# A change to a kernel

A Trainium2 kernel in Tile. Each change is traced through the code before it is run; then its result is given, and at the end why.

## The inputs

From the reference program:

~~~python
D_MODEL = 1024
BATCH = 1
SEQ = 512
DEPTH = 2
DEC_BATCH = 8
DEC_SEQ = 4
PAST_LEN = 512
PAGE_SIZE = 128
N_A_LAYERS = DEPTH // 2
N_B_LAYERS = DEPTH - N_A_LAYERS
HEAD_DIM = 64
RWKV_HEADS = D_MODEL // HEAD_DIM
DECAY_LORA = 64
AAA_LORA = 64
MV_LORA = 32
GN_EPS = 64e-5
RMS_EPS = 1e-6
ATT_HEADS = D_MODEL // HEAD_DIM
ATT_WIDTH = ATT_HEADS * HEAD_DIM
WINDOWS = (128, 512, 2048)
DILATIONS = (1, 4, 16)
N_GROUPS = len(WINDOWS)
ATT_SCALE = HEAD_DIM ** -0.5
ROPE_THETA = 10000.0
NEG_INF = -1e30
kernel_name = 'yoco_rwkv7_dilated_swa_step'
~~~

The reference program's inputs, by name, type and shape:

~~~text
x_prompt: float32 [1, 512, 1024]
x_sample: float32 [8, 4, 1024]
state_wkv: float32 [1, 8, 16, 64, 64]
state_shift: float32 [1, 8, 1024]
cache_kv_g0: float32 [8, 128, 2, 16, 64]
cache_kv_g1: float32 [8, 512, 2, 16, 64]
cache_kv_g2: float32 [8, 512, 2, 16, 64]
a_ln: float32 [1, 1024]
a_mu: float32 [1, 6, 1024]
a_w_in: float32 [1, 4, 1024, 1024]
a_w0: float32 [1, 1024]
a_w_lora_a: float32 [1, 1024, 64]
a_w_lora_b: float32 [1, 64, 1024]
a_a0: float32 [1, 1024]
a_a_lora_a: float32 [1, 1024, 64]
a_a_lora_b: float32 [1, 64, 1024]
a_v0: float32 [0, 1024]
a_v_lora_a: float32 [0, 1024, 32]
a_v_lora_b: float32 [0, 32, 1024]
a_k_k: float32 [1, 1024]
a_k_a: float32 [1, 1024]
a_r_k: float32 [1, 16, 64]
a_gn_w: float32 [1, 1024]
a_gn_b: float32 [1, 1024]
a_w_out: float32 [1, 1024, 1024]
kv_ln: float32 [1024]
w_kv: float32 [1024, 6144]
b_ln: float32 [1, 1024]
b_w_in: float32 [1, 1024, 4096]
b_w_out: float32 [1, 1024, 1024]
final_ln: float32 [1024]
~~~

## The kernel

This version passes the check below. Parts that the changes do not touch are left out, as marked.

~~~python
import numpy as np
import concourse.bass as bass
import concourse.tile as tile
from concourse import mybir
from contextlib import ExitStack
F32 = mybir.dt.float32
F32R = mybir.dt.float32r
AF = mybir.ActivationFunctionType
ALU = mybir.AluOpType
AX = mybir.AxisListType
PSUM = bass.MemoryType.PSUM
DRAM = bass.MemoryType.DRAM
P = 128
D = 1024
KT = 8
NP_ = 512
NS = 32
NT = NP_ + NS
HALF = ((0, 256), (256, 288))
H = 16
L = 64
NH = 9
NV = 3
NZ = 2
NM = 2
NB = 10
NX = 8
NRH = 5
NPT = 2
NPTB = 2
ENG = dict(ue="ss", xk="gvgvgggv", xr="vvvvvgvv", xv="ggvgggvv", xz="gggvgvvg", kp="v", al="v", rh="v", bk="g",
           w="ss", mv="vv", uv="gg", bt="s", kt="v", pr="s", ak="s", yc="s", ye="v", bo="gg", w1="ssss", tt="s")
NPU = 2
NPD = 2
BOTH = (0, 4, 5, 6, 7, 8, 11, 12, 16, 19, 21, 22, 23, 25, 26)
NQ = 4
NPC = 2
PLANB = """K00 Q01 K02 V01 Q00 s00 Q02 k00 K01 s01 x00 V00 K10 Q10 s10 K11 K12 Q11 Q12 s11 x10 V02 t00 t01 t02
# ... lines 39 to 46 left out
NBH = 8
NQK = 12
NVK = 6
NCV = 3
NDB = 2
NSB = 2
NPB = 1
NMB = 2
ENGB = dict(pt="vs", vtok="s", nat="s")
NCH = 8
NR = 2
PLAN = """H0 K0 K1 H1 H2 H3 H4 H5 K2 H6 H7 K3 K4 K5 K6 K7 X3 r0 r7 N a0 r1 a1 b0 e0 b1 e1 T0
X2 r2 r3 a3 r4 a2 r6 r5 X0 v1 v3 v0 b3 e3 M0 P0 F0 F1 F2 v2 C0 C1 b2 o1 F3 C2 C3 M1
P1 F4 F5 C4 e2 F6 C5 v4 F7 o0 C6 a5 T1 b5 o2 e5 a4 v5 M3 P3 F12 F13 C12 C7 b4 e4 T2 M2
P2 a6 b6 e6 F14 F15 o5 C13 C14 v6 a7 C15 F8 F9 F10 o4 C8 C9 F11 C10 b7 e7 M5 v7 P5 M4 P4 F16
# ... lines 62 to 65 left out
GN_EPS = 64e-5
RMS_EPS = 1e-6
DEC = 0.6065306597126334
NEG = -1e30
(P_ALN, P_MU, P_W0, P_A0, P_KK, P_KA, P_RK, P_GW, P_GB, P_KVLN, P_BLN, P_FLN) = (
    0, 1, 7, 8, 9, 10, 11, 12, 13, 14, 15, 16)
NPRM = 17
MU_R, MU_K, MU_V, MU_Z, MU_W, MU_A = 1, 2, 3, 4, 5, 6
class Kern:
    def __init__(self, tc, I, O, dbg=None, stop=None):
        self.tc, self.nc, self.I, self.O = tc, tc.nc, I, O
        self.dbg_fn = dbg
        self.stop = stop
    def dbg(self, name, ap):
        if self.dbg_fn is not None:
            self.dbg_fn(self.nc, name, ap)
    def bpair(self, name):
        t = self.bp.tile([P, 2 * NT], F32R, name=name, tag="B")
        return t[:, 0:NT], t[:, NT:2 * NT]
    def H_(self, name, dt=F32, wide=False):
        t = self.hp.tile([P, 560], dt, name=name, tag="H")
        return t if wide else t[:, 0:NT]
    def eng(self, op, i=0):
        e = ENG[op] if op in ENG else ENGB[op]
        e = e[i % len(e)]
        return {"v": self.nc.vector, "g": self.nc.gpsimd, "s": self.nc.scalar}[e]
    def mv_(self, op, out, in_, i=0):
        e = self.eng(op, i)
        (e.copy if e is self.nc.scalar else e.tensor_copy)(out, in_)
    def common(self, ctx):
        tc, nc = self.tc, self.nc
        self.cp = ctx.enter_context(tc.tile_pool(name="const", bufs=1))
        self.ident = self.cp.tile([P, P], F32, name="ident")
        nc.sync.dma_start(out=self.ident, in_=self.I["cst"][:, 0:P])
        self.prm = self.cp.tile([P, NPRM, KT], F32, name="prm")
        nc.scalar.dma_start(out=self.prm, in_=self.I["prm"])
        self.ones = self.cp.tile([P, P], F32, name="ones")
        nc.vector.memset(self.ones, 1.0)
        self.epsr = self.cp.tile([P, 3], F32, name="epsr")
# ... lines 105 to 108 left out
        self.hid = self.cp.tile([P, NT], F32, name="hid")
        self.dp = ctx.enter_context(tc.tile_pool(name="dscr", bufs=1, space=DRAM))
        self.wst = ctx.enter_context(tc.tile_pool(name="wst", bufs=2))
        self.bp = ctx.enter_context(tc.tile_pool(name="ba", bufs=NB))
        self.whl = ctx.enter_context(tc.tile_pool(name="whl", bufs=2))
    def load_w(self, src, gain=None):
        nc = self.nc
        st = self.wst.tile([P, KT, P], F32, name="wst", tag="wst")
        nc.sync.dma_start(out=st, in_=src)
        hi = self.whl.tile([P, KT, P], F32R, name="whi", tag="whi")
        lo = self.whl.tile([P, KT, P], F32R, name="wlo", tag="wlo")
# ... lines 120 to 129 left out
    def dense(self, w, xs, evac, both=False):
        nc = self.nc
        hi, lo = w
        def mm(ps, hf, kt):
            c0, n = HALF[hf]
            xh, xl = xs[kt]
            for i, (a, x) in enumerate(((hi, xh), (hi, xl), (lo, xh))):
                nc.tensor.matmul(ps[:, :n], lhsT=a[:, kt, :], rhs=x[:, c0:c0 + n], start=(kt == 0 and i == 0),
                                 stop=(kt == KT - 1 and i == 2))
        for hfs in (((0, 1),) if both else ((0,), (1,))):
            ps = {hf: self.pd.tile([P, 512], F32, name="dps", tag="d") for hf in hfs}
# ... lines 141 to 146 left out
    def split(self, src, name, eng=None):
        nc = self.nc
        hi, lo = self.xpair(name)
        nc.scalar.copy(hi, src)
        (eng or nc.vector).tensor_tensor(lo, src, hi.bitcast(F32), op=ALU.subtract)
        return hi, lo
    def sq_add(self, tot, x, kt, tmp, halves=False):
        for c0, n in HALF if halves else ((0, NT),):
            c = slice(c0, c0 + n)
            if kt == 0:
                self.nc.scalar.activation(tot[:, c], x[:, c], AF.Square)
            else:
                self.nc.scalar.activation(tmp[:, c], x[:, c], AF.Square)
                self.nc.vector.tensor_tensor(tot[:, c], tot[:, c], tmp[:, c], op=ALU.add)
    def rms(self, sq, psum, sp):
        nc = self.nc
        ps = psum("rsum")
        r = sp.tile([P, 6], F32, name="rtok", tag="sst", bufs=4)
# ... lines 165 to 178 left out
    def layer_a(self):
        tc, nc, I, O, prm = self.tc, self.nc, self.I, self.O, self.prm
        with ExitStack() as ctx:
            cp = ctx.enter_context(tc.tile_pool(name="ca", bufs=1))
            self.hp = ctx.enter_context(tc.tile_pool(name="ha", bufs=NH))
            rp = ctx.enter_context(tc.tile_pool(name="ra", bufs=NRH))
            bp = self.bp
            xp = ctx.enter_context(tc.tile_pool(name="xa", bufs=NX))
            mp = ctx.enter_context(tc.tile_pool(name="ma", bufs=NM))
            zp = ctx.enter_context(tc.tile_pool(name="za", bufs=NZ))
            np_ = ctx.enter_context(tc.tile_pool(name="na", bufs=8))
            vp = ctx.enter_context(tc.tile_pool(name="va", bufs=NV))
            sp = ctx.enter_context(tc.tile_pool(name="sa", bufs=2))
            tp = ctx.enter_context(tc.tile_pool(name="ta", bufs=1))
            self.pd = ctx.enter_context(tc.tile_pool(name="pd", bufs=NPD, space=PSUM))
            pt = ctx.enter_context(tc.tile_pool(name="pt", bufs=NPT, space=PSUM))
            pu = ctx.enter_context(tc.tile_pool(name="pu", bufs=NPU, space=PSUM))
            pc = ctx.enter_context(tc.tile_pool(name="pc", bufs=NPC, space=PSUM))
            H_ = self.H_
            sl, sv, su, sy = self.sl, self.sv, self.su, self.sy
            scr = {n: self.dp.tile([8, P, NT], F32, name="scr_" + n) for n in "krbcm"}
            rows = [self.dp.tile([4, NP_] if i else [16, NT], F32, name=f"rows{i}") for i in range(5)]
            at = [self.dp.tile([32, 64, 64], F32, name=f"at{g}") for g in range(4)]
            tt = [self.dp.tile([32, 64, 64], F32, name=f"tt{g}") for g in range(4)]
            sa = self.dp.tile([8, 8, 16, 64], F32, name="sas")
            def B_(name):
                return bp.tile([P, 2 * NT], F32, name=name, tag="B")
            def xpair(name):
                t = xp.tile([P, 2 * NT], F32R, name=name, tag="X")
                return t[:, 0:NT], t[:, NT:2 * NT]
            self.xpair = xpair
            def pv(i, kt):
                return prm[:, i, kt:kt + 1]
            def T8(n):
                return pt.tile([P, 512], F32, name=n, tag="t")
            G8 = T8
            def U8(n):
                return pu.tile([P, 512], F32, name=n, tag="u")
            def C8(n):
                return pc.tile([P, 512], F32, name=n, tag="c")
            def R_(name):
                return rp.tile([P, NT], F32, name=name, tag="R")
            def M_(name):
                return mp.tile([P, NT], F32, name=name, tag="M")
# ... lines 223 to 227 left out
            ss = cp.tile([P, KT, 8], F32, name="ss")
            nc.gpsimd.dma_start(out=ss, in_=I["ssT"])
            sel = cp.tile([P, 8, 16], F32, name="sel")
            nc.gpsimd.dma_start(out=sel, in_=I["cst"][:, 512:640])
            msk = cp.tile([P, 2, 64], F32, name="msk")
            nc.gpsimd.dma_start(out=msk, in_=I["cst"][:, 128:256])
            cblk = cp.tile([P, P], F32, name="cblk")
            nc.gpsimd.dma_start(out=cblk, in_=I["cst"][:, 256:384])
            bones = cp.tile([P, P], F32, name="bones")
            nc.gpsimd.dma_start(out=bones, in_=I["cst"][:, 384:512])
            hid = self.hid
            pr2 = cp.tile([P, 5, KT], F32, name="pr2")
# ... lines 240 to 243 left out
            omu = cp.tile([P, 6, KT], F32, name="omu")
            nc.vector.tensor_scalar(omu, prm[:, P_MU:P_MU + 6], -1.0, 1.0, op0=ALU.mult, op1=ALU.add)
            d0 = cp.tile([P, 520], F32, name="d0")
            nc.gpsimd.memset(d0, 1.0)
            nc.gpsimd.memset(d0.rearrange("p (a b) -> p a b", b=65)[:, :, 0:1], 0.0)
            plp = cp.tile([P, 8, 8], F32, name="plp")
            pls = cp.tile([P, 8, 40], F32, name="pls")
# ... lines 251 to 254 left out
            sh = cp.tile([P, KT, 9], F32, name="sh")
            xn = [None] * KT
            def norm(kt):
                t = xn[kt] = np_.tile([P, 560], F32, name="xn", tag="N")
                nc.gpsimd.memset(t[:, 0:1], 0.0)
                nc.gpsimd.tensor_copy(t[:, 513:521], ss[:, kt, :])
                for d, c, n, r in ((1, 0, NP_, bcs[0]), (521, NP_, NS, bcs[1])):
                    nc.vector.scalar_tensor_tensor(t[:, d:d + n], xt[kt][:, c:c + n], pv(P_ALN, kt), r,
                                                   op0=ALU.mult, op1=ALU.mult)
                nc.gpsimd.tensor_copy(sh[:, kt, 0:1], t[:, 512:513])
                nc.gpsimd.tensor_copy(sh[:, kt, 1:9], t[:, 545:553])
            def mix(s, kt, new=M_):
                m = new("mix")
                o = omu[:, s - P_MU, kt:kt + 1]
                nc.scalar.mul(m[:, 0:NP_], xn[kt][:, 1:513], o)
                nc.scalar.mul(m[:, NP_:NT], xn[kt][:, 521:553], o)
                nc.vector.scalar_tensor_tensor(m[:, 0:NP_], xn[kt][:, 0:NP_], pv(s, kt), m[:, 0:NP_],
                                               op0=ALU.mult, op1=ALU.add)
                nc.vector.scalar_tensor_tensor(m[:, NP_:NT], xn[kt][:, 513:545], pv(s, kt), m[:, NP_:NT],
                                               op0=ALU.mult, op1=ALU.add)
                return m
            def mixes(s):
                return [self.split(mix(s, kt), "x", self.eng("xr", kt)) for kt in range(KT)]
            W = I["wa"]
            def proj(u, xs, t):
                def evac(hf, c0, n, ps):
                    self.mv_("pr", t[:, c0:c0 + n], ps)
                self.dense(self.load_w(W[u]), xs, evac, both=u in BOTH)
                return t
            def inv_rows(d):
                n = d.shape[0] * d.shape[1] // P
                v = d.rearrange("r n -> (r n)").rearrange("(p m) -> p m", p=P)
                t = sp.tile([P, 68], F32, name="rinv", tag="rinv", bufs=1)[:, 0:n]
                nc.sync.dma_start(out=t, in_=v)
                nc.vector.reciprocal(t, t)
                nc.sync.dma_start(out=v, in_=t)
            def row_bc(j, p):
                r = rows[j]
                t = H_("rowb")[:, 0:r.shape[1]]
                for h in range(2):
                    i = 2 * p + h if j == 0 else 2 * (p % 2) + h
                    nc.sync.dma_start(out=t[64 * h:64 * h + 64], in_=r[i:i + 1, :].to_broadcast([64, r.shape[1]]))
                return t
# ... lines 298 to 304 left out
            def kproj(p):
                t = H_("kT")
                def evac(hf, c0, n, ps):
                    self.mv_("kt", t[:, c0:c0 + n], ps)
                    sq = sp.tile([P, 288], F32, name="sqk", tag="sqk")
                    nc.scalar.activation(sq[:, :n], ps, AF.Square, scale=pv(P_KK, p))
                    nc.tensor.matmul(ssp[hf][0:16, :n], lhsT=sel[:, p, :], rhs=sq[:, :n],
                                     start=(p == 0), stop=(p == 7))
# ... lines 313 to 333 left out
            def key_norms():
                rs = H_("rs")[0:16]
                for hf, (c0, n) in enumerate(HALF):
                    o = rs[:, c0:c0 + n]
                    nc.vector.tensor_scalar(o, ssp[hf][0:16, :n], 1e-24, None, op0=ALU.max)
                    nc.scalar.activation(o, o, AF.Sqrt)
                nc.sync.dma_start(out=rows[0], in_=rs)
                inv_rows(rows[0])
            AL, RH, BK, AK = ([None] * 8 for _ in range(4))
            PRE, POST = [None] * 8, [None] * 8
            def pre_a(p):
# ... lines 345 to 348 left out
                lb = sp.tile([P, P], F32, name="lb", tag="lb")
# ... lines 350 to 380 left out
            def pre_b(p):
# ... lines 382 to 386 left out
                self.eng("kp", p).tensor_tensor(kp, kp, kT[p], op=ALU.mult)
                nb = ta
                nc.vector.scalar_tensor_tensor(nb, ta, 1.0, kn, op0=ALU.add, op1=ALU.mult)
                sq = sp.tile([P, 4, NS], F32, name="sq", tag="sq")
# ... lines 391 to 396 left out
                def c64(t):
                    return t[:, 0:NP_].rearrange("p (a b) -> p a b", b=64)
# ... lines 399 to 401 left out
                self.eng("al", p).tensor_tensor(AL[p], AL[p], ppv[:, :, 0:64], op=ALU.mult)
                nc.vector.scalar_tensor_tensor(bk[:, :, 0:64], c64(nb), -0.5, ipv[:, :, 1:65], op0=ALU.mult, op1=ALU.mult)
                self.eng("bk", p).tensor_tensor(bk[:, :, 64:128], c64(kp), ipv[:, :, 1:65], op=ALU.mult)
                nc.vector.scalar_tensor_tensor(kp, rT[p], pv(P_RK, p), kp, op0=ALU.mult, op1=ALU.mult)
                self.eng("rh", p).tensor_tensor(RH[p], RH[p], ppv[:, :, 1:65], op=ALU.mult)
                gram(p)
                POST[p] = (kp, sq, st)
            def pre_e(p):
# ... lines 410 to 417 left out
                sqt = sp.tile([P, P], F32, name="sqt", tag="sqt", bufs=1)
                nc.scalar.copy(sqt, ps[:, 0:P])
                nc.sync.dma_start(out=sl.rearrange("q b h c -> (q b) (h c)")[:, p * P:(p + 1) * P], in_=sqt)
                mv = sp.tile([P, 8, 2, 8], F32, name="mv", tag="mv", bufs=1)
# ... lines 422 to 430 left out
                am = sp.tile([64, P], F32, name="am", tag="am")
# ... lines 432 to 435 left out
                amt = sp.tile([64, P], F32, name="amt", tag="am")
# ... lines 437 to 464 left out
            def tinv(g):
                a = tp.tile([P, 1024], F32, name="tA", tag="T", bufs=1)
                x = tp.tile([P, 512], F32, name="tX", tag="tX", bufs=1)
                av, x3 = a.rearrange("p (a b) -> p a b", b=32), x.rearrange("p (a b) -> p a b", b=16)
                lanes = [(q, b, slice(64 * q + 32 * b, 64 * q + 32 * b + 32), slice(32 * b, 32 * b + 32))
                         for q in range(2) for b in range(2)]
                for q, b, r, c in lanes:
# ... lines 472 to 475 left out
                tm = sp.tile([P, 144], F32, name="tT", tag="tT", bufs=1)
# ... lines 477 to 484 left out
                for q, b, r, c in lanes:
                    nc.sync.dma_start(out=tt[g][:, 32 * b + q:32 * b + 32:2, c], in_=xt[r])
            def tmerge(p):
                g = p // 2
                t = TT[p] = H_("TT")[:, 0:512].rearrange("p (c x) -> p c x", c=8)
                ab = sp.tile([P, 8, 32], F32, name="a21", tag="a21", bufs=1)
                for e in range(2):
                    l, q = slice(16 * (p % 2) + 8 * e, 16 * (p % 2) + 8 * e + 8), 64 * e
                    for b in (0, 32):
                        nc.sync.dma_start(out=t[q + b:q + b + 32, :, b:b + 32],
                                          in_=tt[g][l, b:b + 32, b:b + 32].rearrange("c s x -> s c x"))
                    nc.gpsimd.memset(t[q + 32:q + 64, :, 0:32], 0.0)
                    nc.sync.dma_start(out=ab[q + 32:q + 64], in_=at[g][l, 32:64, 0:32].rearrange("c s x -> s c x"))
                w1 = sp.tile([P, 2, 8, 32], F32, name="w1", tag="w1", bufs=1)
# ... lines 499 to 504 left out
                for c in range(8):
                    for e in range(2):
                        q = slice(64 * e, 64 * e + 32)
                        nc.tensor.matmul(pw[1][q, 32 * c:32 * c + 32], lhsT=t[q, c, 0:32],
                                         rhs=self.ident[q, q], start=True, stop=True)
                for i in range(2):
                    for e in range(2):
                        q = slice(64 * e, 64 * e + 32)
                        self.mv_("w1", w1[q, i], pw[i][q, 0:256].rearrange("p (c t) -> p c t", c=8), 2 * i + e)
                ps = U8("xps")
                for c in range(8):
                    for e in range(2):
                        q = slice(64 * e, 64 * e + 32)
                        nc.tensor.matmul(ps[q, 32 * c:32 * c + 32], lhsT=w1[q, 1, c, :], rhs=w1[q, 0, c, :],
                                         start=True, stop=True)
                for e in range(2):
                    q = slice(64 * e, 64 * e + 32)
                    self.mv_("tt", t[q, :, 32:64], ps[q, 0:256].rearrange("p (c t) -> p c t", c=8))
            TT, WW, Y = ([None] * 8 for _ in range(3))
            QQ, MV = {}, {}
            def prechain(p):
                ak, bk, rh, t = AK[p], BK[p], RH[p], TT[p]
                w = ak.rearrange("p c h x -> p (c h x)")
                WW[p] = w.rearrange("p (e c h x) -> p e c h x", e=2, c=4, h=2)
                ps = [U8("wwp") for _ in range(2)]
                for c in range(NCH):
                    e, c2 = c % 2, c // 2
                    q = slice(64 * e, 64 * e + 64)
                    for h in range(2):
                        o = 128 * c2 + 64 * h
                        for m in (0, 64):
                            nc.tensor.matmul(ps[e][m:m + 64, o:o + 64], lhsT=ak[q, c2, h, m:m + 64],
                                             rhs=t[q, 2 * c2 + h, :], start=True, stop=True)
                self.mv_("w", w[:, 0:512], ps[0])
                self.mv_("w", w[:, 512:1024], ps[1], 1)
                Y[p] = np_.tile([P, 560], F32, name="Y", tag="N")[:, 0:NT]
            RA, RB = slice(0, 64), slice(64, 128)
            def feed(p, i):
                bk, rh = BK[p], RH[p]
                pq = [U8("qvp"), U8("qbp")]
                for e in range(2):
                    c = 2 * i + e
                    for h in range(2):
                        r = slice(64 * h, 64 * h + 64)
                        for m in (0, 64):
                            nc.tensor.matmul(pq[h][m:m + 64, 64 * e:64 * e + 64], lhsT=bk[r, c, m:m + 64],
                                             rhs=rh[r, c, :], start=True, stop=True)
                for e in range(2):
                    t = 64 * (2 * i + e)
                    nc.tensor.transpose(pq[0][0:64, 256 + P * e:384 + P * e], vT[p][:, t:t + 64], self.ident)
                qq = QQ[p, i] = sp.tile([P, 2, 2, 64], F32, name="Q", tag="Q", bufs=NQ)
                for h in range(2):
                    nc.vector.tensor_tensor(qq[:, h], pq[h][:, 0:128].rearrange("p (e x) -> p e x", e=2),
                                            msk[:, None, 1, :].to_broadcast([P, 2, 64]), op=ALU.mult)
                mv = MV[p, i] = sp.tile([P, 2, 2, 64], F32, name="mv", tag="MV", bufs=NQ)
                v = pq[0][0:64, 256:512].rearrange("p (e h x) -> p e h x", e=2, h=2)
                self.mv_("mv", mv[RB, :, 0, :], v[:, :, 0, :])
                self.mv_("mv", mv[RA, :, 1, :], v[:, :, 1, :], 1)
                if i == 0:
                    nc.gpsimd.memset(mv[RA, 0, 0, :], 0.0)
                    nc.gpsimd.memset(mv[RB, 0, 1, :], 0.0)
                b2 = bk[:, 2 * i:2 * i + 2]
                nc.gpsimd.tensor_tensor(b2, b2, plp[:, p, 2 * i:2 * i + 2, None].to_broadcast([P, 2, P]), op=ALU.mult)
                for e in range(2):
                    nc.tensor.transpose(pq[1][:, 256 + P * e:384 + P * e], b2[:, e], self.ident)
                self.mv_("bt", b2.rearrange("p c x -> p (c x)"), pq[1][:, 256:512])
            def step(p, c2):
                uv = sp.tile([P, 2, 2, 64], F32, name="uv", tag="uv", bufs=2)
                mv, qq = MV[p, c2], QQ[p, c2]
                self.mv_("uv", uv[RB, :, 0, :], mv[RB, :, 0, :])
                self.mv_("uv", uv[RB, :, 1, :], mv[RA, :, 1, :], 1)
                ps = C8("cps")
                for e in range(2):
                    c, o = 2 * c2 + e, 128 * e
                    for h, r in ((0, RA), (1, RB)):
                        nc.tensor.matmul(ps[r, o:o + 64], lhsT=WW[p][:, e, c2, h, :], rhs=mv[:, e, h, :],
                                         start=(e == 0), stop=True, skip_group_check=True)
                    for h, r in ((0, RA), (1, RB)):
                        self.mv_("ue", uv[RA, e, h, :], ps[r, o:o + 64], h)
                    for h, r in ((0, RA), (1, RB)):
                        nc.tensor.matmul(ps[r, o + 64:o + 128], lhsT=BK[p][:, c, 64 * h:64 * h + 64],
                                         rhs=uv[:, e, h, :], start=False, stop=True,
                                         skip_group_check=True)
                    if c < 7:
                        nx = MV[p, c2 + e]
                        d = (nx[RA, 1 - e, 0, :], nx[RB, 1 - e, 1, :])
                    else:
                        fin = sp.tile([P, 64], F32, name="fin", tag="fin")
                        d = (fin[RA], fin[RB])
                    for h, r in ((0, RA), (1, RB)):
                        nc.vector.scalar_tensor_tensor(d[h], mv[r, e, h, :], plp[r, p, c:c + 1],
                                                       ps[r, o + 64:o + 128], op0=ALU.mult, op1=ALU.add)
                    y = 256 + 64 * e
                    for h, r in ((0, RA), (1, RB)):
                        nc.tensor.matmul(ps[r, y:y + 64], lhsT=mv[r, e, h, :], rhs=RH[p][r, c, :],
                                         start=False, stop=False, skip_group_check=True)
                    for h, r in ((0, RA), (1, RB)):
                        nc.tensor.matmul(ps[r, y:y + 64], lhsT=uv[:, e, h, :], rhs=qq[:, h, e, :],
                                         start=False, stop=True, skip_group_check=True)
                self.mv_("ye", Y[p][:, 128 * c2:128 * c2 + 128], ps[:, 256:384])
                if c2 == 3:
                    nc.sync.dma_start(out=O["wkvp"][p], in_=fin)
            def bonus(p):
                t = zp.tile([P, NT], F32, name="bsum", tag="Z")
                nc.sync.dma_start(out=t, in_=scr["b"][p])
                nc.gpsimd.tensor_copy(pls[:, p, 0:32], vT[p][:, NP_:NT])
                self.eng("bo").tensor_tensor(t, t, vT[p], op=ALU.mult)
                self.eng("bo", 1).tensor_scalar(t, t, pv(P_GB, p), None, op0=ALU.add)
                nc.gpsimd.dma_start(out=scr["c"][p], in_=t)
            def lane_values(p):
                ps = T8("vps")
                nc.tensor.transpose(ps[0:40, 0:P], pls[:, p, :], self.ident)
                svt = sp.tile([40, P], F32, name="svt", tag="svt", bufs=1)
                nc.scalar.copy(svt, ps[0:40, 0:P])
                nc.sync.dma_start(out=sv.rearrange("q h c -> q (h c)")[:, p * P:(p + 1) * P], in_=svt)
            def sample_lanes():
                q1, q2, lv = H_("q1"), H_("q2"), H_("lv")
                for j, t in enumerate((q1, q2)):
                    nc.sync.dma_start(out=t[:, 0:512].rearrange("p (q c) -> p q c", q=8),
                                      in_=sl.rearrange("q b h c -> (b h) q c")[:, 8 * j:8 * j + 8, :])
# ... lines 625 to 629 left out
                gs = sp.tile([P, 8, 8], F32, name="gs", bufs=1)
# ... lines 631 to 637 left out
                def lane(t, j):
                    return t[:, 64 * j:64 * j + 64]
                def acc(dst, a, sc):
                    nc.vector.scalar_tensor_tensor(dst, a, sc, dst, op0=ALU.mult, op1=ALU.add)
# ... lines 642 to 652 left out
            YS = cp.tile([P, 8, NS], F32, name="YS")
            ZS = cp.tile([P, 8, NS], F32, name="ZS")
            Z = [None] * 8
            normed = set()
            def gn_sample():
                for p in range(8):
                    y = sp.tile([32, P], F32, name="yt", tag="yt", bufs=1)
# ... lines 660 to 668 left out
                sq = sp.tile([P, 288], F32, name="sqs", tag="sqk")
# ... lines 670 to 697 left out
            def gn_apply(g):
                normed.add(g)
                for p in (2 * g, 2 * g + 1):
                    y = Y[p][:, 0:NP_]
                    bv = H_("bv")[:, 0:NP_]
                    nc.sync.dma_start(out=bv, in_=scr["c"][p][:, 0:NP_])
                    nrm = row_bc(1 + g, p)
                    nc.vector.tensor_tensor(y, y, nrm, op=ALU.mult)
                    nc.vector.scalar_tensor_tensor(y, y, pv(P_GW, p), bv, op0=ALU.mult, op1=ALU.add)
            def zproj(p):
                hold = p // 2 not in normed
                if hold:
                    Z[p] = zp.tile([P, NT], F32, name="zg", tag="Z")
                def evac(hf, c0, n, ps):
                    th = sp.tile([P, 288], F32, name="zth", tag="sqk")
                    t = Z[p][:, c0:c0 + n] if hold else th[:, :n]
                    nc.scalar.activation(th[:, :n], ps, AF.Tanh, scale=0.5)
                    nc.vector.scalar_tensor_tensor(t, th[:, :n], 1.0, ps, op0=ALU.add, op1=ALU.mult)
                    if hf:
                        nc.gpsimd.tensor_copy(ZS[:, p], t[:, 256:288])
                    if not hold:
                        y = Y[p][:, c0:c0 + 256]
                        nc.vector.scalar_tensor_tensor(y, y, 0.5, t[:, 0:256], op0=ALU.mult, op1=ALU.mult)
                self.dense(self.load_w(W[24 + p]), xz, evac, both=24 + p in BOTH)
            def gate(p):
                if Z[p] is not None:
                    y = Y[p][:, 0:NP_]
                    nc.vector.scalar_tensor_tensor(y, y, 0.5, Z[p][:, 0:NP_], op0=ALU.mult, op1=ALU.mult)
                nc.vector.scalar_tensor_tensor(Y[p][:, NP_:NT], YS[:, p], 0.5, ZS[:, p], op0=ALU.mult, op1=ALU.mult)
            def vproj(p):
                vT[p] = proj(16 + p, xv, vp.tile([P, NT], F32, name="vT", tag="V"))
            def zmix():
                for kt in range(KT):
                    m = mix(MU_Z, kt)
                    nc.sync.dma_start(out=scr["m"][kt], in_=m)
            xr = []
            def rproj(p):
                t = proj(8 + p, xr, R_("rT"))
                if p < NR:
                    rT[p] = t
                else:
                    nc.sync.dma_start(out=scr["r"][p], in_=t)
            def xrsplit():
                xr.extend(mixes(MU_R))
            def xvsplit():
                for kt in range(KT):
                    xv.append(self.split(mix(MU_V, kt), "x", self.eng("xv", kt)))
            def xzsplit():
                for kt in range(KT):
                    m = M_("xm")
                    nc.sync.dma_start(out=m, in_=scr["m"][kt])
                    xz.append(self.split(m, "x", self.eng("xz", kt)))
            xv, xz = [], []
            fns = dict(K=kproj, H=hidden, N=lambda p: key_norms(), r=rproj, a=pre_a, b=pre_b, e=pre_e, T=tinv, v=vproj,
                       M=tmerge, P=prechain, F=lambda j: feed(j // 4, j % 4), C=lambda j: step(j // 4, j % 4), o=bonus,
                       h=lane_values, z=zproj, g=gate, G=gn, I=gn_apply,
                       X=lambda p: (xvsplit, xzsplit, zmix, xrsplit)[p](), S=lambda p: sample_lanes(),
                       Y=lambda p: gn_sample())
# ... lines 756 to 764 left out
                def evac(hf, c0, n, ps):
                    o = ho[:, 0:NP_].rearrange("p (r i) -> p i r", r=4)
                    nc.vector.tensor_tensor(o[:, 64 * hf:64 * hf + 64, :],
                                            ps[:, 0:256].rearrange("p (i r) -> p i r", r=4),
                                            xr[:, c0:c0 + 256].rearrange("p (i r) -> p i r", r=4), op=ALU.add)
                    if hf:
                        nc.vector.tensor_tensor(ho[:, NP_:NT], ps[:, 256:288], xr[:, NP_:NT], op=ALU.add)
# ... lines 772 to 782 left out
    def layer_b(self):
        tc, nc, I, O, prm = self.tc, self.nc, self.I, self.O, self.prm
        with ExitStack() as ctx:
            cp = ctx.enter_context(tc.tile_pool(name="cb", bufs=1))
            self.hp = ctx.enter_context(tc.tile_pool(name="hb", bufs=NBH))
            self.xpair = self.bpair
            qk = ctx.enter_context(tc.tile_pool(name="qk", bufs=NQK))
            vk = ctx.enter_context(tc.tile_pool(name="vk", bufs=NVK))
            pq = ctx.enter_context(tc.tile_pool(name="pq", bufs=2))
            sp = ctx.enter_context(tc.tile_pool(name="sb", bufs=2))
            self.pd = ctx.enter_context(tc.tile_pool(name="pdb", bufs=NDB, space=PSUM))
            cv = ctx.enter_context(tc.tile_pool(name="cv", bufs=NCV))
            ps_ = ctx.enter_context(tc.tile_pool(name="psb", bufs=NSB, space=PSUM))
            pp_ = ctx.enter_context(tc.tile_pool(name="ppb", bufs=NPB, space=PSUM))
            po_ = ctx.enter_context(tc.tile_pool(name="pob", bufs=1, space=PSUM))
            pm_ = ctx.enter_context(tc.tile_pool(name="pmb", bufs=NMB, space=PSUM))
            H_ = self.H_
            cosn = cp.tile([P, NT], F32, name="cosn")
            sinn = cp.tile([P, NT], F32, name="sinn")
            mskn = cp.tile([P, 256], F32, name="mskn")
            mskp = cp.tile([P, 256], F32, name="mskp")
            mskl = cp.tile([P, 816], F32, name="mskl")
            mskd = cp.tile([P, 4], F32, name="mskd")
            fold = cp.tile([P, 16], F32, name="fold")
# ... lines 807 to 810 left out
            qd = cp.tile([P, 6, 256], F32, name="qd")
            nc.vector.memset(qd, 0.0)
            G = [cp.tile([P, NT], F32, name=f"G{p}") for p in range(8)]
            def load_h(kt):
                t = H_("hr")
                (nc.sync if kt % 2 else nc.scalar).dma_start(out=t, in_=self.hs[kt])
                return t
# ... lines 818 to 821 left out
            W = I["wb"]
            exn = [self.dp.tile([512, 4], F32, name=f"exn{p}") for p in range(8)]
            exp_ = [self.dp.tile([512, 4], F32, name=f"exp{p}") for p in range(8)]
            def tri(t):
                return t[:, 0:NP_].rearrange("p (i r) -> p r i", r=4)
            def rope(w, g, name):
                nat, swp = H_("nat"), H_("swp")
                def evac(hf, c0, n, ps):
                    self.mv_("nat", nat[:, c0:c0 + n], ps)
# ... lines 831 to 836 left out
                t = qk.tile([P, NT], F32, name=name, tag="qk")
# ... lines 838 to 845 left out
            def vproj(w, g, p):
                vt = H_("vt")
                def evac(hf, c0, n, ps):
                    hb = hbc[:, c0:c0 + n]
                    if g:
                        nc.vector.tensor_tensor(vt[:, c0:c0 + n], ps, hb, op=ALU.mult)
                    else:
                        v = "p (r i) -> p r i"
                        nc.vector.tensor_tensor(tri(vt)[:, 2 * hf:2 * hf + 2, :], ps[:, 0:256].rearrange(v, r=2),
                                                hb[:, 0:256].rearrange(v, r=2), op=ALU.mult)
                        if hf:
                            nc.vector.tensor_tensor(vt[:, NP_:NT], ps[:, 256:288], hb[:, 256:288], op=ALU.mult)
                self.dense(w, xs, evac)
                nc.sync.dma_start(out=O["vT"][g, p], in_=vt)
                ps = pm_.tile([P, 4, P], F32, name="vtp", tag="t")
                for n in range(4):
                    nc.tensor.transpose(ps[:, n], vt[:, n * P:(n + 1) * P], self.ident)
                t = vk.tile([P, 4, P], F32, name="vtok", tag="v")
                self.mv_("vtok", t, ps)
                return vt, t
            def zproj(w, p):
                zg = H_("zg")
                def evac(hf, c0, n, ps):
                    th = sp.tile([P, 288], F32, name="zth", tag="zth")
                    z = zg[:, c0:c0 + n]
                    nc.vector.tensor_tensor(z, ps, hbc[:, c0:c0 + n], op=ALU.mult)
                    nc.scalar.activation(th[:, :n], z, AF.Tanh, scale=0.5)
                    nc.vector.scalar_tensor_tensor(z, th[:, :n], 1.0, z, op0=ALU.add, op1=ALU.mult)
                self.dense(w, xs, evac)
                return zg
            def scores(st, l):
                Q, K = st["Q"], st["K"]
                stats = st["stats", l] = sp.tile([P, 4, 2, 2], F32, name=f"st{l}", tag=f"st{l}")
                for h in range(2):
                    r = slice(64 * h, 64 * h + 64)
                    if l:
                        s = self.bp.tile([P, 2 * NT], F32, name="s", tag="B")[:, 0:1024]
                        s = s.rearrange("p (b k) -> p b k", b=4)
                    else:
                        s = pq.tile([P, 4, 256], F32, name="s", tag="s")
                    st["s", l, h] = s
                    for b0 in (0, 2):
                        ps = ps_.tile([P, 2, 256], F32, name="sps", tag="s")
# ... lines 889 to 902 left out
                    nm = sp.tile([P, 4], F32, name="nm", tag="nm")
# ... lines 904 to 908 left out
            def join(st, p):
                stats = [st["stats", l] for l in range(2)]
                oth = [sp.tile([P, 4, 2, 2], F32, name=f"ot{l}", tag=f"ot{l}") for l in range(2)]
# ... lines 912 to 919 left out
                for l in range(2):
                    a, ot = stats[l], oth[l]
                    e = sp.tile([P, 2, 4, 2], F32, name=f"e{l}", tag=f"e{l}")
                    f = sp.tile([P, 2, 4, 2], F32, name=f"f{l}", tag=f"f{l}")
# ... lines 924 to 937 left out
            def attend(st, i):
                l, half, g = ((0, 1, 0), (0, 0, 0), (1, 0, 1), (1, 1, 2))[i]
                if i == 0:
                    st["o"] = po_.tile([P, 512], F32, name="ops", tag="o")
# ... lines 942 to 945 left out
                for h in range(2):
                    ps = pp_.tile([P, 4, P], F32, name="ptp", tag="p")
                    for b in range(b0, 4):
                        nc.tensor.transpose(ps[:, b], st["s", l, h][:, b, half * P:(half + 1) * P], self.ident)
                    pt = sp.tile([P, 4, P], F32, name="pt", tag="pt")
# ... lines 951 to 962 left out
            def pack_qk(p, Q):
                pp = p % 2
                for g in range(3):
                    v = qd[:, 3 * pp + g].rearrange("p (b t h) -> p t b h", t=8, h=4)
                    for hh in range(2):
                        r = slice(64 * hh, 64 * hh + 64)
                        nc.gpsimd.tensor_copy(v[r, 0:4, :, 2 * pp + hh],
                                              Q[g][r, NP_:NT].rearrange("p (t b) -> p t b", b=8))
            def pack_v(p, Vt, tk):
                pp = p % 2
                pk = sp.tile([P, 2, 3, 4, 4], F32, name="pk", tag="pk")
                for g in range(3):
                    nc.gpsimd.tensor_copy(pk[:, :, g], Vt[g][:, NP_:NT].rearrange("p (t h b) -> p h t b", t=4, h=2))
                ps = pm_.tile([P, 512], F32, name="pkp", tag="t")
                for hf in range(2):
                    nc.tensor.transpose(ps[0:48, hf * P:(hf + 1) * P], pk[:, hf].rearrange("p g t b -> p (g t b)"),
                                        self.ident)
                nc.scalar.copy(tk[:, :, pp * P:(pp + 1) * P], ps[0:48, 0:256].rearrange("p (h c) -> p h c", h=2))
            def sample_scores(q, Ks, hf):
                for _ in (0,):
                    ps1 = pm_.tile([P, 512], F32, name="sc1", tag="t")
                    ps2 = pm_.tile([P, 512], F32, name="sc2", tag="t")
                    for pp in range(2):
                        for i in range(3):
                            kc = cv.tile([P, 4, 256], F32, name="kc", tag="cv")
# ... lines 988 to 1006 left out
                    s = sp.tile([P, 816], F32, name="sl", tag="sl", bufs=1)
                    st = sp.tile([P, 6], F32, name="sst", tag="sst", bufs=4)
# ... lines 1009 to 1016 left out
                    pT = sp.tile([P, 7, P], F32, name="spT", tag="spT")
                    ps1 = pm_.tile([P, 512], F32, name="st1", tag="t")
# ... lines 1019 to 1021 left out
                    ps2 = pm_.tile([P, 512], F32, name="st2", tag="t")
# ... lines 1023 to 1028 left out
            def sample_out(q, hf, pT, st, tk):
                for _ in (0,):
                    po = pm_.tile([P, 512], F32, name="spo", tag="t")
                    for i in range(6):
                        vc = cv.tile([P, 4, 256], F32, name="vc", tag="cv")
# ... lines 1034 to 1039 left out
                    dg = sp.tile([P, 4, 64], F32, name="dg", tag="dg")
# ... lines 1041 to 1044 left out
            def sample_fold(q, dgs, zgs):
                ps = pm_.tile([P, 512], F32, name="sfo", tag="t")
                for pp in range(2):
                    o = ps[:, 32 * pp:32 * pp + 32].rearrange("p (t h b) -> p t h b", t=4, h=2)
                    for hf in range(2):
                        nc.tensor.matmul(o[:, :, hf], lhsT=dgs[hf][:, 2 * pp:2 * pp + 2].rearrange("p h c -> p (h c)"),
                                         rhs=fold.rearrange("p (t b) -> p t b", t=4), start=True, stop=True)
                    nc.vector.scalar_tensor_tensor(G[2 * q + pp][:, NP_:NT], ps[:, 32 * pp:32 * pp + 32], 0.5,
                                                   zgs[pp], op0=ALU.mult, op1=ALU.mult)
            def wt(p, i):
                return self.load_w(W[p * 10 + i], P_KVLN if i < 6 else P_BLN)
            S = [dict(K=[None] * 3, Q=[None] * 3, V=[None] * 3, Vt=[None] * 3) for p in range(8)]
            SQ = [dict(zs=[None] * 2, dg=[None] * 2) for q in range(4)]
            def tok(t):
# ... lines 1059 to 1086 left out
                elif k == "v":
                    if "tk" not in SQ[q]:
                        SQ[q]["tk"] = sp.tile([48, 2, 256], F32, name="tk", tag="tk", bufs=1)
# ... lines 1090 to 1092 left out
                elif k == "z":
                    s["z"] = zproj(wt(p, 9), p)
                    zs = SQ[q]["zs"][p % 2] = sp.tile([P, NS], F32, name="zs", tag=f"zs{p % 2}")
# ... lines 1096 to 1106 left out
                def evac(hf, c0, n, ps):
                    nc.vector.tensor_tensor(G[p][:, c0:c0 + n], ps, hr[:, c0:c0 + n], op=ALU.add)
                self.dense(w, gx, evac)
                self.sq_add(sq8, G[p], p, H_("sqo") if p else None, halves=p == 7)
            fb = self.rms(sq8, lambda n: pm_.tile([P, 512], F32, name=n, tag="t"), sp)
# ... lines 1112 to 1117 left out
    def fake(self):
        nc, I = self.nc, self.I
# ... lines 1120 to 1122 left out
        for kt in range(8):
            t = self.wst.tile([P, KT, P], F32, name="fk", tag="wst").rearrange("p a b -> p (a b)")[:, 0:NT]
# ... lines 1125 to 1136 left out
    def new_state(self):
        tc, nc, I, O = self.tc, self.nc, self.I, self.O
        sp = self.stp
        uv = sp.tile([P, 4, 64], F32, name="su_", bufs=1)
        vv = sp.tile([P, 5, 64], F32, name="sv_", bufs=1)
        bk = sp.tile([P, 8, 64], F32, name="sk_", bufs=1)
# ... lines 1143 to 1145 left out
        for i in range(16):
            s = sp.tile([P, 4, 64], F32, name="sS", tag="sS")
            t = sp.tile([P, 4, 64], F32, name="sT", tag="sT", bufs=1)
# ... lines 1149 to 1156 left out
    def body(self, only_a=False, only_b=False):
        tc, nc = self.tc, self.nc
        with ExitStack() as ctx:
            self.common(ctx)
            self.hs = self.dp.tile([KT, P, NT], F32, name="hs")
            self.sl = self.dp.tile([16, 8, 16, 64], F32, name="slanes")
            self.sv = self.dp.tile([40, 16, 64], F32, name="svs")
            self.su = self.dp.tile([P, 256], F32, name="sus")
            self.sy = self.dp.tile([4, 8, 16, 64], F32, name="sys")
# ... lines 1166 to 1171 left out
            self.stp = ctx.enter_context(tc.tile_pool(name="nst", bufs=2))
            self.layer_b()
def prep(inp):
    f = {k: np.asarray(v) for k, v in inp.items()}
    A = {}
    x = np.concatenate([f["x_prompt"][0], np.swapaxes(f["x_sample"], 0, 1).reshape(NS, D)], 0)
    def featp(a):
        return np.ascontiguousarray(np.swapaxes(a.reshape(KT, P, -1), 0, 1))
# ... lines 1180 to 1187 left out
    def units(w):
        return w.reshape(KT, P, -1, P).transpose(2, 1, 0, 3)
# ... lines 1190 to 1192 left out
    def heads(w, o):
        return w[:, o:o + D].reshape(KT, P, 8, P).transpose(2, 1, 0, 3)
    wkv, wb = f["w_kv"], f["b_w_in"][0]
    per = [heads(wkv, g * D) for g in range(3)] + [heads(wkv, (3 + g) * D) for g in range(3)]
# ... lines 1197 to 1199 left out
    c0, c1, c2 = (f[f"cache_kv_g{g}"].reshape(8, -1, 2, 4, 4, 64) for g in range(3))
# ... lines 1201 to 1265 left out
_OUTS = {"sh": (P, KT, 9), "wkvp": (8, P, 64), "wkvs": (P, 4096), "kT": (3, 8, P, NT), "vT": (3, 8, P, NT),
         "yT": (8, P, NT)}
def finish(r):
    def seq(a):
        return a[:, 0:NP_].reshape(-1, 4, 128).transpose(2, 1, 0).reshape(NP_, -1)
    def smp(a):
        return a[:, NP_:NT].reshape(-1, 4, 8).transpose(2, 1, 0)
# ... lines 1273 to 1287 left out
def kernel(**inputs):
# ... lines 1289 to 1292 left out
    for name, a in prep(inputs).items():
        a = np.ascontiguousarray(a)
        arrays[f"in_{name}"] = a
        ins[name] = nc.dram_tensor(f"in_{name}", a.shape, mybir.dt.from_np(a.dtype), kind="ExternalInput").ap()
    for name, shape in _OUTS.items():
        outs[name] = nc.dram_tensor(f"out_{name}", shape, F32, kind="ExternalOutput").ap()
# ... lines 1299 to 1303 left out
~~~

## The check

Each version is built for the chip and then run in the instruction-level simulator with its race detector on. The run must end, and the outputs must be finite and agree with the reference within bounds. A version can fail by a data race, a semaphore race, a deadlock, NaN or inf, wrong values, a read of memory that it has not written, or a refusal by the build. The simulator fills memory that was never written with NaN and refuses most reads of bytes that still belong to an earlier tile. Tile gives a tile its slot at its first write; tiles of one tag take their slots in the order in which the code first writes them, while other ready work may be reordered; a deadlock over slots is found when the kernel is built. The race detector takes semaphore waits and drains, with what follows from them, as order. Queue order serves between TensorE's matmuls and transposes, except in the row-tile case below; on another engine it does not order a compute instruction's write after an earlier compute instruction's read, whatever the distance. It also counts as data races, when nothing orders them, two engines on one PSUM bank and 32-partition quadrant, reads included; two matmuls from different row tiles of one tiling mode into one bank and quadrant; and two Pool instructions in which different Q7 cores both read or both write the same 16 partitions, the cores being counted from each operand's start partition. A wait on an engine's compute instruction covers its earlier compute instructions. Most reads of SBUF or PSUM bytes last written under another tensor's name are refused, padding included.

## Change 1, to the kernel above

~~~diff
--- before.py
+++ after.py
@@ -28,8 +28,8 @@
 NRH = 5
 NPT = 2
 NPTB = 2
-ENG = dict(ue="ss", xk="gvgvgggv", xr="vvvvvgvv", xv="ggvgggvv", xz="gggvgvvg", kp="v", al="v", rh="v", bk="g",
-           w="ss", mv="vv", uv="gg", bt="s", kt="v", pr="s", ak="s", yc="s", ye="v", bo="gg", w1="ssss", tt="s")
+ENG = dict(zz="ss", xk="gvgvgggv", xr="vvvvvgvv", xv="ggvgggvv", xz="gggvgvvg", kp="v", al="v", rh="v", bk="g",
+           w="ss", mv="ss", bt="s", kt="v", pr="s", ak="s", yc="s", ye="s", bo="gg", w1="ssss", tt="s")
 NPU = 2
 NPD = 2
 BOTH = (0, 4, 5, 6, 7, 8, 11, 12, 16, 19, 21, 22, 23, 25, 26)
@@ -520,41 +520,40 @@
                 for e in range(2):
                     q = slice(64 * e, 64 * e + 32)
                     self.mv_("tt", t[q, :, 32:64], ps[q, 0:256].rearrange("p (c t) -> p c t", c=8))
-            TT, WW, Y = ([None] * 8 for _ in range(3))
-            QQ, MV = {}, {}
+            TT, WT, Y = ([None] * 8 for _ in range(3))
+            YZ, MV = {}, {}
+            RA, RB = slice(0, 64), slice(64, 128)
+            RH2 = (RA, RB)
             def prechain(p):
-                ak, bk, rh, t = AK[p], BK[p], RH[p], TT[p]
-                w = ak.rearrange("p c h x -> p (c h x)")
-                WW[p] = w.rearrange("p (e c h x) -> p e c h x", e=2, c=4, h=2)
+                ak, t = AK[p], TT[p]
+                w = WT[p] = ak.rearrange("p c h x -> p (c h x)").rearrange("p (c x) -> p c x", c=8)
                 ps = [U8("wwp") for _ in range(2)]
                 for c in range(NCH):
                     e, c2 = c % 2, c // 2
                     q = slice(64 * e, 64 * e + 64)
-                    for h in range(2):
-                        o = 128 * c2 + 64 * h
-                        for m in (0, 64):
-                            nc.tensor.matmul(ps[e][m:m + 64, o:o + 64], lhsT=ak[q, c2, h, m:m + 64],
-                                             rhs=t[q, 2 * c2 + h, :], start=True, stop=True)
-                self.mv_("w", w[:, 0:512], ps[0])
-                self.mv_("w", w[:, 512:1024], ps[1], 1)
+                    for h, r in enumerate(RH2):
+                        o = P * (c % 4)
+                        nc.tensor.matmul(ps[c // 4][r, o:o + P], lhsT=t[q, 2 * c2 + h, :], rhs=ak[q, c2, h, :],
+                                         start=True, stop=True)
+                self.mv_("w", w[:, 0:4].rearrange("p c x -> p (c x)"), ps[0])
+                self.mv_("w", w[:, 4:8].rearrange("p c x -> p (c x)"), ps[1], 1)
                 Y[p] = np_.tile([P, 560], F32, name="Y", tag="N")[:, 0:NT]
-            RA, RB = slice(0, 64), slice(64, 128)
             def feed(p, i):
-                bk, rh = BK[p], RH[p]
+                bk, rh, w = BK[p], RH[p], WT[p]
                 pq = [U8("qvp"), U8("qbp")]
                 for e in range(2):
                     c = 2 * i + e
-                    for h in range(2):
-                        r = slice(64 * h, 64 * h + 64)
+                    for h, r in enumerate(RH2):
                         for m in (0, 64):
-                            nc.tensor.matmul(pq[h][m:m + 64, 64 * e:64 * e + 64], lhsT=bk[r, c, m:m + 64],
+                            o = m if h == 0 else 64 - m
+                            nc.tensor.matmul(pq[h][o:o + 64, 64 * e:64 * e + 64], lhsT=bk[r, c, m:m + 64],
                                              rhs=rh[r, c, :], start=True, stop=True)
                 for e in range(2):
                     t = 64 * (2 * i + e)
                     nc.tensor.transpose(pq[0][0:64, 256 + P * e:384 + P * e], vT[p][:, t:t + 64], self.ident)
-                qq = QQ[p, i] = sp.tile([P, 2, 2, 64], F32, name="Q", tag="Q", bufs=NQ)
+                x = YZ[p, i] = sp.tile([P, 2, 2, P], F32, name="yz", tag="Q", bufs=NQ)
                 for h in range(2):
-                    nc.vector.tensor_tensor(qq[:, h], pq[h][:, 0:128].rearrange("p (e x) -> p e x", e=2),
+                    nc.vector.tensor_tensor(x[:, :, h, 0:64], pq[h][:, 0:128].rearrange("p (e x) -> p e x", e=2),
                                             msk[:, None, 1, :].to_broadcast([P, 2, 64]), op=ALU.mult)
                 mv = MV[p, i] = sp.tile([P, 2, 2, 64], F32, name="mv", tag="MV", bufs=NQ)
                 v = pq[0][0:64, 256:512].rearrange("p (e h x) -> p e h x", e=2, h=2)
@@ -567,41 +566,42 @@
                 nc.gpsimd.tensor_tensor(b2, b2, plp[:, p, 2 * i:2 * i + 2, None].to_broadcast([P, 2, P]), op=ALU.mult)
                 for e in range(2):
                     nc.tensor.transpose(pq[1][:, 256 + P * e:384 + P * e], b2[:, e], self.ident)
-                self.mv_("bt", b2.rearrange("p c x -> p (c x)"), pq[1][:, 256:512])
+                b = pq[1][:, 256:512].rearrange("p (e h x) -> p e h x", e=2, h=2)
+                self.mv_("bt", x[:, :, 0, 64:128], b[:, :, 0, :])
+                self.mv_("bt", x[RA, :, 1, 64:128], b[RB, :, 1, :])
+                self.mv_("bt", x[RB, :, 1, 64:128], b[RA, :, 1, :])
+                for e in range(2):
+                    for h, r in enumerate(RH2):
+                        nc.tensor.matmul(pq[h][:, P * e:P * e + P], lhsT=w[r, 2 * i + e, :], rhs=x[r, e, h, :],
+                                         start=True, stop=True)
+                for h, r in enumerate(RH2):
+                    o = RH2[1 - h]
+                    v = pq[h][:, 0:256].rearrange("p (e x) -> p e x", e=2)
+                    nc.vector.tensor_tensor(x[o, :, h, :], v[o], x[o, :, h, :], op=ALU.add)
+                    nc.vector.tensor_tensor(x[r, :, h, 0:64], v[r, :, 0:64], rh[r, 2 * i:2 * i + 2, :], op=ALU.add)
+                    self.mv_("zz", x[r, :, h, 64:128], v[r, :, 64:128], h)
             def step(p, c2):
-                uv = sp.tile([P, 2, 2, 64], F32, name="uv", tag="uv", bufs=2)
-                mv, qq = MV[p, c2], QQ[p, c2]
-                self.mv_("uv", uv[RB, :, 0, :], mv[RB, :, 0, :])
-                self.mv_("uv", uv[RB, :, 1, :], mv[RA, :, 1, :], 1)
+                mv, x = MV[p, c2], YZ[p, c2]
                 ps = C8("cps")
                 for e in range(2):
-                    c, o = 2 * c2 + e, 128 * e
-                    for h, r in ((0, RA), (1, RB)):
-                        nc.tensor.matmul(ps[r, o:o + 64], lhsT=WW[p][:, e, c2, h, :], rhs=mv[:, e, h, :],
+                    c, o = 2 * c2 + e, 64 * e
+                    for h, r in enumerate(RH2):
+                        nc.tensor.matmul(ps[r, o:o + 64], lhsT=x[:, e, h, 64:128], rhs=mv[:, e, h, :],
                                          start=(e == 0), stop=True, skip_group_check=True)
-                    for h, r in ((0, RA), (1, RB)):
-                        self.mv_("ue", uv[RA, e, h, :], ps[r, o:o + 64], h)
-                    for h, r in ((0, RA), (1, RB)):
-                        nc.tensor.matmul(ps[r, o + 64:o + 128], lhsT=BK[p][:, c, 64 * h:64 * h + 64],
-                                         rhs=uv[:, e, h, :], start=False, stop=True,
-                                         skip_group_check=True)
                     if c < 7:
                         nx = MV[p, c2 + e]
                         d = (nx[RA, 1 - e, 0, :], nx[RB, 1 - e, 1, :])
                     else:
                         fin = sp.tile([P, 64], F32, name="fin", tag="fin")
                         d = (fin[RA], fin[RB])
-                    for h, r in ((0, RA), (1, RB)):
-                        nc.vector.scalar_tensor_tensor(d[h], mv[r, e, h, :], plp[r, p, c:c + 1],
-                                                       ps[r, o + 64:o + 128], op0=ALU.mult, op1=ALU.add)
-                    y = 256 + 64 * e
-                    for h, r in ((0, RA), (1, RB)):
-                        nc.tensor.matmul(ps[r, y:y + 64], lhsT=mv[r, e, h, :], rhs=RH[p][r, c, :],
-                                         start=False, stop=False, skip_group_check=True)
-                    for h, r in ((0, RA), (1, RB)):
-                        nc.tensor.matmul(ps[r, y:y + 64], lhsT=uv[:, e, h, :], rhs=qq[:, h, e, :],
+                    for h, r in enumerate(RH2):
+                        nc.vector.scalar_tensor_tensor(d[h], mv[r, e, h, :], plp[r, p, c:c + 1], ps[r, o:o + 64],
+                                                       op0=ALU.mult, op1=ALU.add)
+                    y = 128 + 64 * e
+                    for h, r in enumerate(RH2):
+                        nc.tensor.matmul(ps[r, y:y + 64], lhsT=mv[:, e, h, :], rhs=x[:, e, h, 0:64],
                                          start=False, stop=True, skip_group_check=True)
-                self.mv_("ye", Y[p][:, 128 * c2:128 * c2 + 128], ps[:, 256:384])
+                self.mv_("ye", Y[p][:, 128 * c2:128 * c2 + 128], ps[:, 128:256])
                 if c2 == 3:
                     nc.sync.dma_start(out=O["wkvp"][p], in_=fin)
             def bonus(p):
~~~

### Trace

1. The hunks in order.
- `ENG`: `ue` becomes `zz="ss"`, `uv` goes, `mv` and `ye` move from VectorE to ScalarE.
- `prechain`: `WW` becomes `WT` (`ak` viewed `[P, 8, 128]`); `lhsT` and `rhs` swap; the bank becomes `ps[c // 4]` instead of `ps[e]`; the output is `[r, o:o + P]`. Pool `pu`, tag `u`, two slots.
- `feed`, head: for `h == 1` the output halves swap; tile `Q` `[P,2,2,64]` becomes `yz` `[P,2,2,P]`, same tag, `bufs=NQ`.
- `feed`, tail: three `bt` copies from `pq[1]` into `x`; four new matmuls into `pq[h]`; two VectorE adds and one ScalarE copy per head.
- `step`: `uv`, its copies and two matmul groups go; the columns of `cps` used shrink to 0:256.

2. Engine keys. The printed uses of `"uv"` and `"ue"` are all in the removed lines of `step`; `"zz"` resolves to ScalarE for `h` 0 and 1. `mv`, `ye`, `bt` and `zz` read PSUM on ScalarE, which may read it.

3. Space. Tag `Q` grows from 2·2·64·4 = 1024 B to 2048 B per slot, times `NQ = 4`: +4096 B. Tag `uv` frees 2 × 1024 B. Net +2048 B per partition. The total cannot be formed for certain, as lines of `common`, `pre_a`, `pre_b` and `pre_e` are left out. PSUM pools are unchanged.

4. `prechain` shapes. `lhsT=t[q, 2 * c2 + h, :]` is 64 × 64. `ak[q, c2, h, :]` has 128 columns: the old code sliced `m:m + 64` for `m` in (0, 64), and 4·2·128 = 1024 matches the old `w[:, 512:1024]`. The output `[r, o:o + P]` is 64 partitions × 128 columns. Both inputs start at `64 * e`; the shapes agree.

5. `prechain` loop, with row tile `q` (operand start) and bank.
- Old: `ps[e]` with `q = slice(64 * e, ...)`: rows 0:64 only into bank 0, rows 64:128 only into bank 1.
- New, c=0: e=0, rows 0:64, `ps[0]`; h=0 to partitions 0:64, h=1 to 64:128, columns 0:128.
- c=1: e=1, rows 64:128, `ps[0]` again; h=0 to partitions 0:64, h=1 to 64:128, columns 128:256.
- c=2: e=0, rows 0:64, `ps[0]`, columns 256:384; c=3: rows 64:128, columns 384:512.
- c=4: rows 0:64, `ps[1]`, columns 0:128; c=7: rows 64:128, `ps[1]`, columns 384:512.

All are 64 × 64 tiles (K = 64, M = 64), one tiling mode.

6. Do two row tiles now write one bank and quadrant? c=0, h=0 (tile row 0) and c=1, h=0 (tile row 64) both write `ps[0]`, quadrants 0 and 1; the h=1 pair shares quadrants 2 and 3. The Trainium skill, "PSUM — Partial Sum Buffer", states that two TensorE writes from different row tiles of one tiling mode into one bank and quadrant collide, that a different address in the same bank and quadrant does not help, and that software must synchronise them. Disjoint columns therefore close nothing.

7. Is anything between them? The eight matmuls into `ps[0]` are traced back to back with no other engine's access to that tile; `self.mv_("w", ..., ps[0])` comes after the loop. Their inputs `t` and `ak` are only read, so no dependency routes through another engine. Tile gives two TensorE instructions queue order only, and the check excludes queue order across row tiles. A wait that c=1 may carry is on the producers of `t[64:128]` or `ak[64:128]`, which do not follow c=0. The pair is unordered at the first `P` of the plan, `P0`, and again at every row alternation of every `prechain`.

8. Flags in `prechain`. Each matmul has `start=True, stop=True` and nothing accumulates; clearing bits leaves earlier data. The `w` copies overwrite `ak`: `w[:, 0:4]` is bytes of `ak[:, 0:2]`, read by c=0..3; `w[:, 4:8]` is `ak[:, 2:4]`, read by c=4..7. Tile orders each ScalarE write after those TensorE reads by semaphore.

9. `feed` matmuls by row tile. First group: `pq[h]` takes rows `r = RH2[h]` only, so one row tile per bank, with the swap `o = 64 - m` changing only the column tile. New group: `pq[h][:, P * e:P * e + P]`, `lhsT=w[r, 2 * i + e, :]` 64 × 128, `rhs=x[r, e, h, :]` 64 × 128; bank 0 gets rows 0:64, bank 1 rows 64:128. These wait for the VectorE mask products and the ScalarE `bt` copies that write `x`, which themselves follow the earlier matmuls and transposes into the same banks. The banks stay apart by row tile here.

10. Who writes `x` before the first read? Columns 0:64, all partitions, both heads: the mask `tensor_tensor`. Columns 64:128: h=0 by the first `bt` copy on all partitions, h=1 by the second (RA) and third (RB). The tile is fully written under its own name `yz`. `v = pq[h][:, 0:256]` is fully written by the two new matmuls over 128 partitions.

11. The new VectorE operands. `tensor_tensor(x[o, :, h, :], v[o], x[o, :, h, :])` has one PSUM input, one SBUF input, exact in-place. The second add reads `v[r]` and `rh[r]`, again one of each. It overwrites `x[r, :, h, 0:64]`, last read by TensorE, and Tile inserts that wait. The `zz` copy and the second add touch the same bank and quadrants from two engines; Tile's bank tracker serialises same-bank pairs of two engines within a tile. The two VectorE neighbours write disjoint partitions of `x`.

12. Mask with the swap. `msk[:, None, 1, :]` is applied to all 128 partitions; for h=1 the halves m=0 and m=64 have changed places. Whether the mask rows are the same in both halves depends on `cst`, whose building is left out. This stays open as a matter of values only.

13. `step`. All matmuls now have K = 128 (`x[:, e, h, ...]`, `mv[:, e, h, :]`), one row tile. e=0: `start=True` clears bits on RA quadrants (h=0) and RB quadrants (h=1), writes 0:64; y at 128:192 finds clear bits and overwrites. e=1: 64:128 and 192:256, bits clear, overwritten. `ye` reads 128:256, fully written. For h=1, `mv` holds values on RA and state on RB, and `x` holds the `o = RA` part and the `r = RB` part to match. For c2=0, e=0, `nx = MV[p, 0]` slot `1 - e = 1`; c=7 writes `fin`. The removed `uv` block takes with it only waits for its own copies; `BK[p]` is now last read by the transposes in `feed`, and slot needs fall or stay equal.

14. Weighing. The row-tile conflict in `prechain` follows from printed lines, holds on every schedule and is reached at `P0`, before any `feed` or `step`. The possible space refusal (step 3) rests on a total that cannot be formed, with growth of 2 KiB; the mask question (step 12) would show only at the final comparison. The forecast is a data race reported between matmuls c=0 and c=1 on the first `wwp` bank.

Verdict before the run: it fails with a data race (chance of passing: 5 in 100).

### Result

The version failed with a data race.

~~~text
PsumBankConflict: PSUM bank conflict (core 0): PE WRITE(wwp_2371) and the earlier PE WRITE(wwp_2371) both use PSUM bank 5, partitions 0-31, and nothing orders them: the earlier instruction is PE instruction #1164 and engine PE is only synchronized with PE instructions through #1157. PSUM collision: two Tensor Engine matmuls from different row tiles (stationary operands at SBUF partitions 0 and 64, tiling mode 64x64) write the same PSUM bank quadrant (partitions 0-63 and 0-63) without ordering. The PE array runs different row tiles of one tiling mode concurrently; on trn2 this is NRT error 1004 (PSUM_COLLISION) at 4 or more fp32 columns per matmul and silently wrong sums at 1-2 columns.
Prior Instruction I-2373 :  PE Matmult wait:S[Activation_49]>=247 out=[dt.float32@wwp_2371_set:[[512, 64], [1, 128]]] in=[dt.float32@ak_1334_set:[[1088, 64], [1, 128]], dt.float32@TT_2303_set:[[560, 64], [1, 64]]] start_tensor_calc=True stop_tensor_calc=True tile_size=(64, 64) tile_position=(0, 0) 
Current Instruction I-2375 :  PE Matmult wait:S[Activation_49]>=248 out=[dt.float32@wwp_2371_set+128:[[512, 64], [1, 128]]] in=[dt.float32@ak_1334_set+69632:[[1088, 64], [1, 128]], dt.float32@TT_2303_set+35840:[[560, 64], [1, 64]]] start_tensor_calc=True stop_tensor_calc=True tile_size=(64, 64) tile_position=(64, 0) 
~~~

## Trying a fix

Steps 5 to 7 found this. I-2373 is c=0 (row tile 0, column 0) and I-2375 is c=1 (row tile 64, offset 128), both in `wwp_2371`, bank 5. `ps[c // 4]` mixes the row tiles; banks must go by `e`, with copies restoring chunk order.

~~~diff
--- before.py
+++ after.py
@@ -533,9 +533,10 @@
                     q = slice(64 * e, 64 * e + 64)
                     for h, r in enumerate(RH2):
-                        o = P * (c % 4)
-                        nc.tensor.matmul(ps[c // 4][r, o:o + P], lhsT=t[q, 2 * c2 + h, :], rhs=ak[q, c2, h, :],
+                        o = P * c2
+                        nc.tensor.matmul(ps[e][r, o:o + P], lhsT=t[q, 2 * c2 + h, :], rhs=ak[q, c2, h, :],
                                          start=True, stop=True)
-                self.mv_("w", w[:, 0:4].rearrange("p c x -> p (c x)"), ps[0])
-                self.mv_("w", w[:, 4:8].rearrange("p c x -> p (c x)"), ps[1], 1)
+                for e in range(2):
+                    self.mv_("w", w.rearrange("p (c e) x -> p c e x", e=2)[:, :, e, :],
+                             ps[e].rearrange("p (c x) -> p c x", c=4), e)
                 Y[p] = np_.tile([P, 560], F32, name="Y", tag="N")[:, 0:NT]
             def feed(p, i):
~~~

Bank `ps[e]` now takes only row tile `64 * e`, four blocks of 128 columns filling 512. The copies put block `c2` into chunk `2 * c2 + e`, so `w[r, 2 * i + e, :]` in `feed` is unchanged. Each copy overwrites `ak` bytes read by both row tiles, but follows all the matmuls in the code, so Tile makes it wait. The build already passed, which settles space. The mask rows from `cst` and a later race remain open, and look unlikely. Chance of passing: 85 in 100.

The patched version passed the check.

The run confirms the cause and the patch, not run on a chip: it cures the fault, as each `wwp` bank takes one row tile. In the cause, "banks must go by `e`" is too strong; a semaphore wait would also order the row tiles. The patch gives up one overlap: the first copy now overwrites chunks that trips through c=7 read, not only c=0 to 3. No other printed place needs mending.

## Why change 1 failed

The rule stands in the message and in the Trainium skill, "PSUM — Partial Sum Buffer": two matmuls from different row tiles of one tiling mode may not write one bank and quadrant at once, and queue order between them does not count. Before the change `ps[e]` protected these lines, with one bank per row tile.

A chip would likely be harmed: these matmuls write 128 columns, and 4 or more raise error 1004 when the writes overlap (not run).

The trace in hindsight. Steps 5 to 7 decided it. Steps 5 and 6 hold, and so does step 7 on the pair c=0 and c=1. Its "at every row alternation" goes too far: from c=3 to c=4 the row tile changes, but so does the bank.

Step 4 inferred the 128 columns of `ak` from old slices, its allocation being left out; the message's `[1, 128]` confirms them. The message does not print `p`, so `P0` in steps 7 and 14 is likely, from the plan order.

Steps 3 and 12 rested on left-out lines. The failing version was built, so the 2048 B of growth fits. The patched version keeps the half swap and the mask lines and agrees with the reference in the simulator, which closes the mask doubt for this check. The trace named no second fault, and the patched version showed none.

To carry over. When a change alters which PSUM tile a loop of matmuls with K below 128 writes, list the operand start partition against bank and quadrant for each trip. Where two row tiles of one tiling mode meet in one bank and quadrant, even on disjoint columns, give them separate banks or separate quadrants, or order them with a semaphore wait.
